# A change to a kernel

A Trainium2 kernel in raw Bass. Each change is traced through the code before it is run; then its result is given, and at the end why.

## The inputs

From the reference program:

~~~python
D_MODEL = 1024
BATCH = 1
SEQ = 512
DEPTH = 2
DEC_BATCH = 8
DEC_SEQ = 4
PAST_LEN = 2048
PAGE_SIZE = 128
N_META = 16
BLOCK = 128
META_PAD = BLOCK - N_META
CHUNK_A = 128
CHUNK_C = 64
H_A = 4
DK_A = 128
DV_A = 128
H_B = 8
DH_B = 64
H_C = 4
DK_C = 128
DV_C = 256
GATE_RANK = 16
GATE_TAU = 16.0
SB_BIAS_INIT = -6.5
D_FF = 4 * D_MODEL
N_EVEN = (DEPTH + 1) // 2
N_ODD = DEPTH // 2
MIX_EVEN = H_A * DV_A + H_B * DH_B
MIX_ODD = H_C * DV_C
EVEN_SPLITS = (H_A * DK_A, H_A * DK_A, H_A * DV_A, H_A * DV_A, H_A, H_A, H_B * DH_B, H_B * DH_B, H_B * DH_B)
ODD_SPLITS = (H_C * DK_C, H_C * DK_C, H_C * DV_C, H_C * DV_C, GATE_RANK)
EVEN_IN = sum(EVEN_SPLITS)
ODD_IN = sum(ODD_SPLITS)
EPS = 1e-6
kernel_name = "hybrid_mlstm_stickbreak_gla_decode_step"
f32 = jnp.float32
_drawn_inputs = setup_inputs
def setup_inputs(seed: int = 0) -> dict:
    key = jax.random.key(seed)
    ks = jax.random.split(key, 24)
    n_pages = PAST_LEN // PAGE_SIZE
    n_pool = (DEC_BATCH * n_pages * 5) // 4
    nrm = jax.random.normal
    page_table = jax.random.permutation(ks[8], n_pool)[:DEC_BATCH * n_pages].reshape(DEC_BATCH, n_pages).astype(jnp.int32)
    b_gate_even = jnp.concatenate([0.1 * nrm(ks[12], (N_EVEN, H_A)), 3.0 + 0.1 * nrm(ks[13], (N_EVEN, H_A))], axis=-1)
    return {
        "x_prompt": nrm(ks[0], (BATCH, SEQ, D_MODEL), f32),
        "x_sample": nrm(ks[1], (DEC_BATCH, DEC_SEQ, D_MODEL), f32),
        "cache_sb_k": nrm(ks[2], (N_EVEN, n_pool, PAGE_SIZE, H_B, DH_B), f32),
        "cache_sb_v": nrm(ks[3], (N_EVEN, n_pool, PAGE_SIZE, H_B, DH_B), f32),
        "state_mlstm_c": nrm(ks[4], (N_EVEN, DEC_BATCH, H_A, DK_A, DV_A), f32),
        "state_mlstm_n": nrm(ks[5], (N_EVEN, DEC_BATCH, H_A, DK_A), f32),
        "state_mlstm_m": nrm(ks[6], (N_EVEN, DEC_BATCH, H_A), f32),
        "state_gla_s": 0.1 * nrm(ks[7], (N_ODD, DEC_BATCH, H_C, DK_C, DV_C), f32),
        "page_table": page_table,
        "meta_tokens": nrm(ks[9], (N_META, D_MODEL), f32),
        "norm_gains": 1.0 + 0.02 * nrm(ks[10], (DEPTH, 4, D_MODEL), f32),
        "w_in_even": nrm(ks[11], (N_EVEN, D_MODEL, EVEN_IN), f32) * D_MODEL ** -0.5,
        "b_gate_even": b_gate_even,
        "b_sb_even": SB_BIAS_INIT + 0.3 * nrm(ks[23], (N_EVEN, H_B), f32),
        "g_head_even": 1.0 + 0.02 * nrm(ks[14], (N_EVEN, H_A * DV_A), f32),
        "w_out_even": nrm(ks[15], (N_EVEN, MIX_EVEN, D_MODEL), f32) * MIX_EVEN ** -0.5,
        "w_in_odd": nrm(ks[16], (N_ODD, D_MODEL, ODD_IN), f32) * D_MODEL ** -0.5,
        "w_gate_up_odd": nrm(ks[17], (N_ODD, GATE_RANK, H_C * DK_C), f32) * GATE_RANK ** -0.5,
        "b_gate_up_odd": 0.1 * nrm(ks[18], (N_ODD, H_C * DK_C), f32),
        "g_head_odd": 1.0 + 0.02 * nrm(ks[19], (N_ODD, H_C * DV_C), f32),
        "w_out_odd": nrm(ks[20], (N_ODD, MIX_ODD, D_MODEL), f32) * MIX_ODD ** -0.5,
        "w_up": nrm(ks[21], (DEPTH, D_MODEL, D_FF), f32) * D_MODEL ** -0.5,
        "w_down": nrm(ks[22], (DEPTH, D_FF, D_MODEL), f32) * D_FF ** -0.5,
    }
def setup_inputs(seed=0):
    import zlib
    import numpy as np
    out = dict(_drawn_inputs(seed))
    spreads = {}
    factors = {}
    for name, (base, spread) in spreads.items():
        noise = np.random.default_rng([zlib.crc32(name.encode()), seed]).standard_normal(out[name].shape)
        drawn = base * np.exp(spread * noise) if base else spread * noise
        out[name] = __import__('jax').numpy.asarray(drawn.astype(out[name].dtype))
    for name, factor in factors.items():
        out[name] = (out[name] * factor).astype(out[name].dtype)
    return out
~~~

## The kernel

This version passes the check below. Parts that the changes do not touch are left out, as marked.

~~~python
from contextlib import ExitStack
import numpy as np
import concourse.bass as bass
from concourse import mybir
D = 1024
P = 128
KB = D // P
SEQ, N_META, DEC_B, DEC_T = 512, 16, 8, 4
N_SAMP = DEC_B * DEC_T
N_TOK = SEQ + N_SAMP + N_META
HALF = N_TOK // 2
N_TILE = SEQ // P
SAMP0, META0 = SEQ, SEQ + N_SAMP
T4 = N_SAMP + N_META
H_A, H_B, H_C = 4, 8, 4
DH_B = 64
DV_C = 256
N_PAGES = 16
D_FF = 4 * D
EPS = 1e-6
N_EVEN_BLK = 28
QA, KA, VA, OA, QB, KBB, VB = range(0, 28, 4)
N_ODD_BLK = 24
QC, KC, VC, RC = 0, 4, 8, 16
SLAB_TILES = 16
SLAB = SLAB_TILES * P
MLP_GROUPS = D_FF // 512
S_EVEN, S_OUT, S_MLP, S_ODD = 14, 4, 4 * MLP_GROUPS, 12
# ... lines 29 to 67 left out
class Own:
    def __init__(self, eng, sem):
        self.eng, self.sem, self.n, self.loop, self.per = eng, sem, 0, 0, 0
    def link(self, ins):
        self.n += 1
        ins.then_inc(self.sem, 1)
        self.eng.wait_ge(self.sem, self.loop + self.n)
    def start(self, i, per):
        self.loop, self.per, self.n0 = i * per, per, self.n
    def end(self, trips):
        assert self.n - self.n0 == self.per, f"steps per iteration: {self.n - self.n0}"
        self.n, self.loop = self.n0 + trips * self.per, 0
def build(nc, x, weights, w_gate, w_gdn, w_gup, k_cache, v_cache, pages, c_in, gla_in, m_in, gains, g_even, g_odd,
# ... lines 81 to 85 left out
    with ctx:
        sbuf0 = (nc.sbuf_base + 63) // 64 * 64
        def at(name, off, shape, dt=f32):
            return nc.alloc_sbuf_tensor_at(name, shape, dt, offset=sbuf0 + off)
        def sem(name):
            return ctx.enter_context(nc.semaphore(name))
        ROW = N_TOK * 4
        o_hT = 0
        o_M = o_hT + KB * ROW
        o_xn = o_M + 24 * ROW
        o_raw = o_xn + KB * ROW
        o_hi = o_raw + 2 * SLAB * 4
        o_lo = o_hi + 2 * SLAB * 4
# ... lines 99 to 110 left out
        pj = at("pj", o_pj, [P, N_EVEN_BLK, N_TOK])
# ... lines 112 to 120 left out
        bsr = at("bsr", o_s + 384, [P, 32])
# ... lines 122 to 125 left out
        ptab = at("ptab", o_s + 640, [1, P], i32)
# ... lines 127 to 130 left out
        ones = cst[:, C_ONE:C_ONE + P]
        after = cst[:, C_U:C_U + P]
        strict = cst[:, C_SBM:C_SBM + P]
        ps = ctx.enter_context(nc.psum_tensor("ps", [P, 8, 512], f32))
# ... lines 135 to 139 left out
        ext = at("ext", o, [H_A, 3, DEC_B, 5]); o += 512
# ... lines 141 to 155 left out
        hx = at("hx", o, [P, 5, P + 1]); o += 2624
        hn = at("hn", o, [P, 5, P]); o += 2560
        kwm = at("kwm", o, [N_SAMP, DEC_B, P]); o += 4096
        so = at("so", o_s + 1184, [P, N_TOK])
# ... lines 160 to 180 stand in the diff
        z = at("z", o, [P, WA]); o += 4 * WA
        lz = at("lz", o, [P, WA]); o += 4 * WA
        sp = at("sp", o, [P, WA]); o += 4 * WA
        qz = at("qz", o, [P, 2, N_TOK]); o += 2 * ROW
        assert o <= o_pj + 16 * ROW
        o = o_xn
# ... lines 187 to 192 stand in the diff
        own = None
# ... lines 194 to 200 stand in the diff
        def expv(act, out, in_, **k):
            return act.activation(out, in_, ACT.Exp, **k)
        RAW = [sem("raw0"), sem("raw1")]
        CREDIT = 16
        def load_pairs(sp_, first, last):
            with sp_.Fori(first // 2, last // 2) as i:
                for par in range(2):
                    sp_.wait_ge(S["lo"], i * 2 + (par + 1))
                    sp_.dma_start(raw[:, par], weights[bass.ds(i * 2 + par, 1), :, :, :]
# ... lines 210 to 213 left out
        def split_lo(dve, half_s, par):
            dve.wait_ge(S["hi"], half_s * 2 + (par + 1))
            dve.tensor_tensor(wlo[:, par], raw[:, par], whi[:, par].bitcast(f32), ALU.subtract).then_inc(S["lo"], 1)
        def product(pe, out, par, t, hi, lo, first, last):
            pe.matmul(out, whi[:, par, t, :], hi, start=first, stop=False)
            pe.matmul(out, whi[:, par, t, :], lo, start=False, stop=False)
            return pe.matmul(out, wlo[:, par, t, :], hi, start=False, stop=last)
        NS = {"even": S_EVEN, "out0": S_OUT, "odd": S_ODD, "out1": S_OUT}
        PJ0 = {"even": 0, "out0": S_EVEN, "odd": S_EVEN + S_OUT, "out1": S_EVEN + S_OUT + S_ODD}
        COLS = [slice(0, HALF), slice(HALF, N_TOK)]
        def proj_pe(pe, name):
            s0, n0 = SLAB0[name], PJ0[name]
            with pe.Fori(0, NS[name] // 2) as i:
                for par in range(2):
                    pe.wait_ge(S["lo"], i * 2 + (s0 + par + 3))
                    for f in range(2):
                        for h in range(2):
                            bank = 4 * par + 2 * f + h
                            pe.wait_ge(S[("pj_act", "pj_dve")[h]], i * 4 + (2 * n0 + 2 * par + f + 1 + CREDIT - 4))
# ... lines 233 to 235 left out
                            mm.then_inc(S["pj_done"], 1)
        def proj_act(act, name):
            s0, n0 = SLAB0[name], PJ0[name]
            with act.Fori(0, NS[name] // 2) as i:
                for par in range(2):
                    act.wait_ge(S["pj_done"], i * 8 + (4 * (n0 + par) + CREDIT))
                    split_hi(act, i + (s0 + par + 1) // 2, 1 - par)
                    for f in range(2):
                        act.wait_ge(S["pj_done"], i * 8 + (4 * (n0 + par) + 2 * f + 1 + CREDIT))
                        act.activation(pj[:, bass.ds(i * 4 + (2 * par + f), 1), COLS[0]], ps[:, 4 * par + 2 * f, 0:HALF],
                                       ACT.Copy).then_inc(S["pj_act"], 1)
        def proj_dve(dve, name):
            s0, n0 = SLAB0[name], PJ0[name]
            with dve.Fori(0, NS[name] // 2) as i:
                for par in range(2):
                    split_lo(dve, i + (s0 + par + 1) // 2, 1 - par)
                    for f in range(2):
                        dve.wait_ge(S["pj_done"], i * 8 + (4 * (n0 + par) + 2 * f + 2 + CREDIT))
                        dve.tensor_copy(pj[:, bass.ds(i * 4 + (2 * par + f), 1), COLS[1]],
                                        ps[:, 4 * par + 2 * f + 1, 0:HALF]).then_inc(S["pj_dve"], 1)
        def pj_all(eng, name):
            n = 2 * (PJ0[name] + NS[name]) + CREDIT
            eng.wait_ge(S["pj_act"], n)
            eng.wait_ge(S["pj_dve"], n)
        def mlp_pe(pe, L):
            s0, d0, u0 = SLAB0[f"mlp{L}"], 128 * L + CREDIT, 64 * L
            with pe.Fori(0, MLP_GROUPS) as g:
                for par in range(2):
                    pe.wait_ge(S["lo"], g * 4 + (s0 + par + 3))
                    for f in range(2):
                        for h in range(2):
                            j = 4 * par + 2 * f + h
                            pe.wait_ge(S["d_dve"], g * 16 + (d0 - 8 + j + 1))
# ... lines 269 to 272 left out
                for par in range(2):
                    pe.wait_ge(S["lo"], g * 4 + (s0 + par + 5))
                    for h in range(2):
                        if par == 0:
                            pe.wait_ge(S["u_lo"], g * 8 + (u0 + 9 + h))
                        for d in range(4):
# ... lines 279 to 281 left out
                            else:
                                pe.wait_ge(S["d_dve"], g * 16 + (d0 + j + 1))
# ... lines 284 to 287 left out
        def mlp_act(act, L):
            s0, d0, u0 = SLAB0[f"mlp{L}"], 128 * L + CREDIT, 64 * L
            def group(g, last=False):
                for par in range(2):
# ... lines 292 to 296 left out
                    for f in range(2):
                        for h in range(2):
                            j = 4 * par + 2 * f + h
                            act.wait_ge(S["up_done"], g * 8 + (u0 + j + 1))
                            act.wait_ge(S["u_lo"], g * 8 + (u0 + j + 1))
# ... lines 302 to 335 left out
                            dve.tensor_tensor(y, ps[:, 4 * h + d, 0:HALF], y, ALU.add).then_inc(S["d_dve"], 1)
# ... lines 337 to 363 left out
        def prenorm_dve(dve, n, L, g, q):
            for h in range(2):
                dve.wait_ge(S["n_rs"], 2 * n + h + 1)
                for k in range(KB):
                    ins = dve.scalar_tensor_tensor(xn[:, k, COLS[h]], hT[:, k, COLS[h]], gn[:, L, g, k:k + 1],
# ... lines 369 to 376 left out
        def postnorm_dve(dve, n, L, g):
            for h in range(2):
                dve.wait_ge(S["n_rs"], 2 * n + h + 1)
                for k in range(KB):
                    ins = dve.scalar_tensor_tensor(xn[:, k, COLS[h]], pj[:, k, COLS[h]], gn[:, L, g, k:k + 1],
# ... lines 382 to 543 left out
        def mlstm_act(act):
            with act.Fori(0, H_A) as i:
                act.wait_ge(S["m_cp"], i + 1)
                act.activation(so[:, :], pj[:, bass.ds(i + OA, 1), :].rearrange("p a n -> p (a n)"), ACT.Exp, scale=-1.0).then_inc(S["m_a"], 1)
# ... lines 548 to 550 left out
                act.activation(so[:, :], so[:, :], ACT.Exp, scale=-1.0).then_inc(S["m_so"], 1)
# ... lines 552 to 557 left out
                for c in range(5):
                    ins = act.activation(sT[:, 0:P], hn[:, c, :], ACT.Square, accum_out=ssq[:, c:c + 1])
                    ins.then_inc(S["m_sq"], 1)
# ... lines 561 to 563 left out
                act.activation(rs5[:, :], rs5[:, :], ACT.Exp, scale=-0.5).then_inc(S["m_rs"], 1)
# ... lines 565 to 613 left out
        def new_pe(pe):
# ... lines 615 to 621 left out
            pe.matmul(ps[0:N_SAMP, 5, 0:256], after[0:N_SAMP, 0:N_SAMP], spn[:, :], start=True, stop=True).then_inc(S["d_A"], 1)
# ... lines 623 to 626 left out
        def softplus_act(act, src, dst, s, k0):
            act.activation(dst, src, ACT.Abs).then_inc(s, 1)
            act.wait_ge(s, k0 + 1)
            act.activation(dst, dst, ACT.Exp, scale=-1.0).then_inc(s, 1)
            act.wait_ge(s, k0 + 2)
            n = dst.shape[0]
            return act.activation(dst, dst, ACT.Ln, bias=one[0:n, 0:1])
        def new_act(act):
            act.wait_ge(S["d_zs"], 1)
            softplus_act(act, zn[:, :], ln_[:, :], S["a_x"], 0).then_inc(S["d_l"], 1)
            act.wait_ge(S["d_t"], 1)
            act.activation(zn[:, :], zn[:, :], ACT.Exp).then_inc(S["d_e"], 1)
        def new_dve(dve):
            own.link(dve.memset(qbd[:, :, :, :], 0.0))
            for r, c in ((0, 0), (64, 4)):
                ins = dve.tensor_copy(qbd[r:r + 64, :, :, c:c + 4],
# ... lines 643 to 645 left out
            ins.then_inc(S["d_q"], 1)
# ... lines 647 to 650 left out
            v4 = lambda a: a.rearrange("p (s h t) -> p s h t", h=2, t=DEC_T)
            for p in range(4):
                ins = dve.scalar_tensor_tensor(v3(col(zn, p)), v3(ps[0:N_SAMP, 5, 64 * p:64 * p + 64]), DH_B ** -0.5,
                                               bsr[0:N_SAMP, 8 * p:8 * p + 8].rearrange("p (o c) -> p o c", o=1)
                                               .to_broadcast([N_SAMP, DEC_B, 8]), ALU.mult, ALU.add)
            ins.then_inc(S["d_zs"], 1)
            dve.wait_ge(S["d_l"], 1)
            own.link(dve.scalar_tensor_tensor(spn[:, :], zn[:, :], 0.0, ln_[:, :], ALU.max, ALU.add))
            own.link(dve.scalar_tensor_tensor(zn[:, :], zn[:, :], 0.0, ln_[:, :], ALU.min, ALU.subtract))
            msk = cst[0:N_SAMP, C_NEWM:C_NEWM + N_SAMP].rearrange("p (s o t) -> p s o t", o=1, t=DEC_T)\
                .to_broadcast([N_SAMP, DEC_B, 2, DEC_T])
            for p in range(4):
                ins = dve.tensor_tensor(v4(col(spn, p)), v4(col(spn, p)), msk, ALU.mult)
            ins.then_inc(S["d_sp"], 1)
            dve.wait_ge(S["d_A"], 1)
            dve.tensor_tensor(zn[:, :], zn[:, :], ps[0:N_SAMP, 5, 0:256], ALU.subtract).then_inc(S["d_t"], 1)
            dve.wait_ge(S["d_e"], 1)
            for p in range(4):
                ins = dve.tensor_tensor(v4(col(zn, p)), v4(col(zn, p)), msk, ALU.mult)
# ... lines 670 to 749 stand in the diff
        META = slice(WZ, WZ + SEQ)
        METAQ = slice(WZ + SEQ, WA)
        def pair_dve(dve, i):
            blk = lambda b: pj[:, bass.ds(i + b, 1), :].rearrange("p a n -> p (a n)")
            dve.memset(qz[:, :, :], 0.0)
            dve.tensor_copy(bh[:, :], bsb[:, bass.ds(i * 2, 2)])
            own.link(dve.tensor_copy(kP[:, :], blk(KBB)))
            dve.tensor_copy(vF[:, :], blk(VB))
            for j in range(2):
                r = 64 * j
                ins = dve.tensor_copy(qz[r:r + 64, j, :], pj[r:r + 64, bass.ds(i + QB, 1), :].rearrange("p a n -> p (a n)"))
                if j == 0:
                    own.link(ins)
            ins.then_inc(S["a_in"], 1)
            dve.wait_ge(S["v_tr"], i + 1)
            dve.tensor_copy(vP[:, 0:4, :], ps[:, 4, :].rearrange("p (c n) -> p c n", n=P))
            dve.tensor_copy(vP[0:N_META, 4, :], ps[0:N_META, 2, 384:512]).then_inc(S["v_ev"], 1)
        def pz_pe(pe, i, j):
            if j == 0:
                pe.wait_ge(S["a_in"], i + 1)
                for c in range(4):
                    pe.transpose(ps[:, 4, P * c:P * c + P], vF[:, P * c:P * c + P], ident)
# ... lines 772 to 778 stand in the diff
            pe.matmul(ps[0:N_META, 3, 0:SEQ], kP[:, META0:N_TOK], qz[:, j, 0:SEQ], start=True, stop=True)
            pe.matmul(ps[0:N_META, 1, 384:400], kP[:, META0:N_TOK], qz[:, j, META0:N_TOK], start=True, stop=True)\
              .then_inc(S["a_z"], 1)
        def pz_act(act, i, j):
            act.wait_ge(S["a_z"], i * 2 + (j + 1))
            if j == 1:
                act.wait_ge(S["a_w"], i * 2 + 1)
            c = DH_B ** -0.5
            for dst, src in ((z[:, 0:512], ps[:, 0, :]), (z[:, 512:896], ps[:, 1, 0:384]), (z[:, 896:WZ], ps[:, 2, 0:384])):
                ins = act.activation(dst, src, ACT.Identity, scale=c, bias=bh[:, j:j + 1])
# ... lines 789 to 794 stand in the diff
        FULL = [(slice(0, P), slice(0, WZ)), (slice(0, N_META), slice(WZ, WA))]
        def diag_mask(dve, buf):
            for k in range(4):
                dve.tensor_tensor(buf[:, KOFF[k]:KOFF[k] + P], buf[:, KOFF[k]:KOFF[k] + P], strict, ALU.mult)
            return dve.tensor_tensor(buf[0:N_META, METAQ], buf[0:N_META, METAQ], strict[0:N_META, 0:N_META], ALU.mult)
        def psp_dve(dve, i, j):
            dve.wait_ge(S["a_l"], i * 2 + (j + 1))
            for r, c in FULL:
                own.link(dve.scalar_tensor_tensor(sp[r, c], z[r, c], 0.0, lz[r, c], ALU.max, ALU.add))
                own.link(dve.scalar_tensor_tensor(z[r, c], z[r, c], 0.0, lz[r, c], ALU.min, ALU.subtract))
            diag_mask(dve, sp).then_inc(S["a_sp"], 1)
        def suffixes_pe(pe, i, j):
            pe.wait_ge(S["a_sp"], i * 2 + (j + 1))
            for k in range(4):
                b, c = ZB[k]
                pe.matmul(ps[:, b, c:c + WID[k]], after, sp[:, KOFF[k]:KOFF[k] + WID[k]], start=True, stop=k == 3)
                for l in range(k + 1, 4):
                    o_ = P * (l - k)
                    pe.matmul(ps[:, b, c + o_:c + WID[k]], ones, sp[:, KOFF[l]:KOFF[l] + WID[l]], start=False, stop=l == 3)
            pe.matmul(ps[0:N_META, 3, 0:SEQ], after[0:N_META, 0:N_META], sp[0:N_META, META], start=True, stop=False)
            for l in range(4):
                pe.matmul(ps[0:N_META, 3, P * l:SEQ], ones[:, 0:N_META], sp[:, KOFF[l]:KOFF[l] + WID[l]],
                          start=False, stop=l == 3)
            pe.matmul(ps[0:N_META, 1, 384:400], after[0:N_META, 0:N_META], sp[0:N_META, METAQ], start=True, stop=True)\
              .then_inc(S["a_A"], 1)
        def psub_dve(dve, i, j):
            dve.wait_ge(S["a_A"], i * 2 + (j + 1))
            for dst, src in (((slice(0, P), slice(0, 512)), ps[:, 0, :]), ((slice(0, P), slice(512, 896)), ps[:, 1, 0:384]),
                             ((slice(0, P), slice(896, WZ)), ps[:, 2, 0:384]), ((slice(0, N_META), META), ps[0:N_META, 3, :]),
                             ((slice(0, N_META), METAQ), ps[0:N_META, 1, 384:400])):
                ins = dve.tensor_tensor(lz[dst], z[dst], src, ALU.subtract)
            ins.then_inc(S["a_t"], 1)
        def pexp_act(act, i, j):
            act.wait_ge(S["a_t"], i * 2 + (j + 1))
            for r, c in FULL:
                ins = act.activation(lz[r, c], lz[r, c], ACT.Exp)
            ins.then_inc(S["a_e"], 1)
        def pmask_dve(dve, i, j):
            dve.wait_ge(S["a_e"], i * 2 + (j + 1))
            diag_mask(dve, lz).then_inc(S["a_w"], 1)
        def pv_prompt_pe(pe, i, j):
            pe.wait_ge(S["a_w"], i * 2 + (j + 1))
            if j == 1:
                pe.wait_ge(S["a_o"], i * 2 + 1)
            pe.matmul(ps[:, 4, :], vP[0:N_META, 4, :], lz[0:N_META, META], start=True, stop=False)
            for k in range(4):
                pe.matmul(ps[:, 4, P * k:SEQ], vP[:, k, :], lz[:, KOFF[k]:KOFF[k] + WID[k]], start=False, stop=k == 3)
            pe.matmul(ps[:, 2, 384:400], vP[0:N_META, 4, :], lz[0:N_META, METAQ], start=True, stop=True).then_inc(S["a_v"], 1)
        def pout_dve(dve, i, j):
            dve.wait_ge(S["a_v"], i * 2 + (j + 1))
            r = slice(64 * j, 64 * j + 64)
# ... lines 846 to 900 stand in the diff
        cum = at("cum", o_M + 12 * ROW, [P, H_C, N_TOK])
        o = o_M + 16 * ROW
        AT = at("AT", o, [P, 5, H_C, P]); o += 5 * H_C * P * 4
        sfin = at("sfin", o, [P, H_C, DV_C])
# ... lines 905 to 908 left out
        assert o <= o_xn
        o = o_M + 8 * ROW
# ... lines 911 to 954 left out
        def lgate_act(act):
# ... lines 956 to 958 left out
            for h in range(H_C):
                for k in range(2):
                    ins = act.activation(cum[:, h, COLS[k]], ps[:, 2 * h + k, 0:HALF], ACT.Identity, scale=-1.0,
                                         bias=nbg[:, h:h + 1])
            ins.then_inc(S["g_a"], 1)
            act.wait_ge(S["g_a"], 1)
            softplus_act(act, flat(cum[:, :, :]), flat(E[:, :, :]), S["g_a"], 1).then_inc(S["g_l"], 1)
            for l, w in enumerate(LEVELS[:-1]):
                act.wait_ge(S["g_ex"], l + 1)
                e = E[:, :, 0:SEQ] if w > 8 else E[:, :, :]
                act.activation(e, e, ACT.Exp, scale=1.0 / TAU).then_inc(S["g_E"], 1)
            act.wait_ge(S["g_x"], 7)
            act.activation(E[:, :, :], cum[:, :, :], ACT.Exp, scale=-1.0 / TAU).then_inc(S["g_E"], 1)
            act.wait_ge(S["g_ex"], 8)
            act.activation(E[:, :, :], E[:, :, :], ACT.Exp, scale=1.0 / TAU).then_inc(S["g_E"], 1)
            for a, b, c in ((0, 4, cum[:, :, P - 1:SEQ:P]), (4, 12, cum[:, :, SAMP0 + DEC_T - 1:META0:DEC_T]),
                            (12, 13, cum[:, :, N_TOK - 1:N_TOK])):
                act.activation(el[:, :, a:b], c, ACT.Exp, scale=-1.0 / TAU).then_inc(S["g_el"], 1)
        def level_dve(dve, l):
# ... lines 978 to 994 left out
            dve.tensor_tensor(sl(E[:, :, :], hi), r, sl(cum[:, :, :], hi), ALU.subtract).then_inc(S["g_ex"], 1)
# ... lines 996 to 1058 left out
        def gla_dve(dve):
            with dve.Fori(0, H_C // 2) as i:
                own.start(i, 20)
                for j in range(2):
# ... lines 1063 to 1071 left out
                    dve.tensor_copy(gqm[:, :].rearrange("p (s c) -> p s c", c=52)[:, :, 0:4],
                                    gq[:, SAMP0:META0].rearrange("p (s t) -> p s t", t=DEC_T)).then_inc(S["h_cp"], 1)
# ... lines 1074 to 1079 left out
                    dve.tensor_tensor(gkm[:, :, :], KT[0:N_SAMP, 4:5, :].to_broadcast([N_SAMP, DEC_B, P]),
                                      cst[0:N_SAMP, C_SEQM:C_SEQM + DEC_B].rearrange("p (s o) -> p s o", o=1)
                                      .to_broadcast([N_SAMP, DEC_B, P]), ALU.mult).then_inc(S["h_kv"], 1)
# ... lines 1083 to 1088 left out
                    dve.tensor_copy(sfin[:, bass.ds(hd, 1), :], Ss[:, 4:5, :]).then_inc(S["h_S"], 1)
                    dve.wait_ge(S["h_t4"], n)
                    for s in range(DEC_B):
                        b, o_ = SKV[s]
                        ins = dve.scalar_tensor_tensor(s0b[:, j, s, :], s0b[:, j, s, :], elh[:, 4 + s:5 + s],
                                                       ps[:, b, o_:o_ + DV_C], ALU.mult, ALU.add)
                    ins.then_inc(S["h_s0"], 1)
                    dve.wait_ge(S["h_rs"], n)
                    for c in range(4):
                        ins = dve.tensor_scalar(on[:, c, :], ps[:, 4 + c // 2, (c % 2) * DV_C:(c % 2 + 1) * DV_C],
# ... lines 1099 to 1104 left out
                    for b in range(2):
# ... lines 1106 to 1108 left out
                        ins = dve.scalar_tensor_tensor(blk[:, SEQ:N_TOK], ps[:, 0, T4 * b:T4 * b + T4], gos[:, b:b + 1],
                                                       sr[:, b, SEQ:N_TOK], ALU.mult, ALU.mult)
                    ins.then_inc(S["h_mix"], 1)
# ... lines 1112 to 1114 left out
        def gla_act(act):
            with act.Fori(0, H_C // 2) as i:
                for j in range(2):
# ... lines 1118 to 1120 left out
                    act.activation(sr[:, :, :], rr, ACT.Exp, scale=-1.0).then_inc(S["h_a"], 1)
# ... lines 1122 to 1124 left out
                    act.activation(sr[:, :, :], sr[:, :, :], ACT.Exp, scale=-1.0).then_inc(S["h_sg"], 1)
# ... lines 1126 to 1133 left out
                    act.activation(grs[:, :], grs[:, :], ACT.Exp, scale=-0.5).then_inc(S["h_rs"], 1)
# ... lines 1135 to 1177 left out
        SLD = [sem("sld0"), sem("sld1")]
# ... lines 1179 to 1181 left out
        def _(sp_):
            for half in range(2):
                sp_.dma_start(hT[:, 4 * half:4 * half + 4, :], x[:, 4 * half:4 * half + 4, :]).then_inc(S["xld"], 16)
            for dst, src in ((cst[:, :], const), (gn[:, :, :, :], gains), (gev[:, :], g_even), (god[:, :], g_odd),
                             (bgu[:, :], b_gup), (bsb[:, :], b_sb), (bsr[:, :], b_sbrow), (bg[:, :], b_gate),
                             (ptab[:, :], pages), (mst[:, :], m_in), (wg[:, :, :], w_gate)):
# ... lines 1188 to 1195 stand in the diff
        def _(pool):
            pool.wait_ge(S["pj_done"], 4 * S_EVEN + CREDIT)
            pool.dma_start(rows[:, R_RST, :], reset[0:H_A, :]).then_inc(S["rst"], 16)
            pool.dma_start(c0[:, :, :, :], c_in).then_inc(S["c0ld"], 16)
            pool.wait_ge(S["pj_act"], 2 * S_EVEN + CREDIT)
            pool.wait_ge(S["pj_dve"], 2 * S_EVEN + CREDIT)
            for b in range(2):
                pool.dma_start(kv_out[:, 4 * b:4 * b + 4, :], pj[:, KBB + 4 * b:KBB + 4 * b + 4, :]).then_inc(S["out"], 16)
# ... lines 1204 to 1210 left out
            pool.sem_inc(S["scr_free"], 2)
# ... lines 1212 to 1214 left out
            pool.wait_ge(S["pj_done"], 4 * (PJ0["odd"] + S_ODD) + CREDIT)
# ... lines 1216 to 1226 left out
            pool.dma_start(s_prompt.rearrange("h p n -> p h n"), sfin[:, :, :]).then_inc(S["sst"], 16)
            pool.wait_ge(S["sst"], 16 * (H_C + 1))
            pool.sem_inc(S["sfree"], 1)
            pool.wait_ge(S["n_h"], 8)
            pool.dma_start(y_out, hT[:, :, :]).then_inc(S["out"], 16)
# ... lines 1232 to 1238 stand in the diff
            gates_pe(pe)
            pe.wait_ge(S["n_lo"], 2)
            proj_pe(pe, "even")
            rows_pe(pe)
            mlstm_pe(pe)
# ... lines 1244 to 1261 left out
            norm_pe(pe, 5)
            norm_pe(pe, 6)
            pe.wait_ge(S["n_lo"], 12)
            mlp_pe(pe, 1)
# ... lines 1266 to 1271 stand in the diff
            split_hi(act, 0, 0)
            norm_act(act, 0, hT, split=0)
            gates_act(act)
            proj_act(act, "even")
            rows_act(act)
            mlstm_act(act)
# ... lines 1278 to 1284 stand in the diff
            norm_act(act, 1, pj[:, 0:8, :])
            act.wait_ge(S["n_h"], 2)
            norm_act(act, 2, hT, split=1)
            mlp_act(act, 0)
            act.wait_ge(S["d_dve"], 128 + CREDIT)
            norm_act(act, 3, pj[:, 0:8, :])
# ... lines 1291 to 1301 left out
            norm_act(act, 5, pj[:, 0:8, :])
# ... lines 1303 to 1305 left out
            act.wait_ge(S["d_dve"], 256 + CREDIT)
            norm_act(act, 7, pj[:, 0:8, :])
        @block.vector
        def _(dve):
# ... lines 1310 to 1321 left out
            dve.wait_ge(S["scr_free"], 2)
# ... lines 1323 to 1410 left out
~~~

## The check

Each version is built for the chip and then run in the instruction-level simulator with its race detector on. The run must end, and the outputs must be finite and agree with the reference within bounds. A version can fail by a data race, a semaphore race, a deadlock, NaN or inf, wrong values, a read of memory that it has not written, or a refusal by the build. The simulator fills memory that was never written with NaN and refuses most reads of bytes that still belong to an earlier tile. The race detector takes semaphore waits and drains, with what follows from them, as order. Queue order serves between TensorE's matmuls and transposes, except in the row-tile case below; on another engine it does not order a compute instruction's write after an earlier compute instruction's read, whatever the distance. It also counts as data races, when nothing orders them, two engines on one PSUM bank and 32-partition quadrant, reads included; two matmuls from different row tiles of one tiling mode into one bank and quadrant; and two Pool instructions in which different Q7 cores both read or both write the same 16 partitions, the cores being counted from each operand's start partition. A wait on an engine's compute instruction covers its earlier compute instructions. Most reads of SBUF or PSUM bytes last written under another tensor's name are refused, padding included.

## Change 1, to the kernel above

~~~diff
--- before.py
+++ after.py
@@ -160,21 +160,22 @@
         cfin = at("cfin", o, [P, H_A, P + 1]); o += 2080
         assert o <= o_xn
         c0 = at("c0", o_xn, [P, H_A, DEC_B, P + 1])
-        o = o_M
-        kbuf = at("kbuf", o, [P, 2, 4, 4, P]); o += 16384
-        vbuf = at("vbuf", o, [P, 2, 4, 512]); o += 16384
+        PG = N_PAGES // 4
+        GB = PG * 4 * P * 4
+        ROWN = 4 * DEC_B
+        kbuf = [at(f"kbuf{g}", (o_hi + GB, o_lo + GB, o_M, o_M + GB)[g], [P, PG, 4, P]) for g in range(4)]
+        vbuf = [at(f"vbuf{g}", o_M + (2 + g) * GB, [P, PG, 4 * P]) for g in range(4)]
+        o = o_M + 6 * GB
         qbd = at("qbd", o, [P, 4, DEC_B, 8]); o += 1024
-        zg = at("zg", o, [P, 2, P]); o += 1024
-        lg = at("lg", o, [P, 2, P]); o += 1024
-        sg = at("sg", o, [P, 2, P]); o += 1024
-        ssg = at("ssg", o, [P, 2, P]); o += 1024
-        acc = at("acc", o, [P, 32]); o += 128
         zn = at("zn", o, [N_SAMP, 256]); o += 1024
         ln_ = at("ln_", o, [N_SAMP, 256]); o += 1024
         spn = at("spn", o, [N_SAMP, 256]); o += 1024
+        assert o <= o_xn
+        o = o_raw
+        zg = at("zg", o, [P, N_PAGES, ROWN]); o += 2048
+        lg = at("lg", o, [P, 2, N_PAGES, ROWN]); o += 4096
         osn = at("osn", o, [P, 256]); o += 1024
-        vnew = at("vnew", o, [N_SAMP, 4, P]); o += 2048
-        assert o <= o_xn
+        assert o <= o_raw + SLAB * 4
         o = o_pj + 4 * ROW
         WZ = 1280
         WA = WZ + SEQ + N_META
@@ -187,6 +188,10 @@
         kP = at("kP", o, [P, N_TOK]); o += ROW
         vF = at("vF", o, [P, N_TOK]); o += ROW
         vP = at("vP", o, [P, 5, P]); o += 2560
+        vnew = at("vnew", o, [N_SAMP, 4, P]); o += 2048
+        sg = at("sg", o, [P, ROWN, 1 + N_PAGES]); o += 2176
+        ssg = at("ssg", o, [P, ROWN, 1 + N_PAGES]); o += 2176
+        smk = at("smk", o, [P, ROWN, 1 + N_PAGES]); o += 2176
         bh = at("bh", o, [P, 2]); o += 32
         assert o <= o_raw
         KOFF = [0, 512, 896, 1152]
@@ -194,7 +199,7 @@
         NAMES = """scr_free mout xld cld out hi lo used pj_done pj_act pj_dve gate gate_ev up_done dn_done
             u_act u_hi u_lo d_dve n_sq n_ss n_rs n_xn n_hi n_lo n_h dve act rst rows1 rows2 gt gts_ok
             m_cp m_tr m_bc m_qk m_si m_kv m_qm m_D m_so m_S m_kvs m_in m_C m_it m_hn m_rs m_y m_yt m_end
-            a_in a_q a_z a_l a_sp a_A a_t a_w a_v a_o b_pt kv0 kv1 kv_used b_z b_zs b_l b_sp b_A b_t b_w b_pv b_ev
+            a_in a_q a_z a_l a_sp a_A a_t a_w a_v a_o b_pt k_used v_used b_z b_zs b_l b_sp b_A b_t b_w b_pv b_ev
             v_tr v_ev r_a r_e c0ld m_a m_sq d_q d_z d_sp d_A d_w d_o d_zs d_l d_t d_e a_x a_x2 a_e b_x wgl gd_ps gd_ok g_lg g_nb g_a g_l g_ex g_E g_el g_x g_p g_c grst h_cp h_tr h_kv h_kvs h_S h_t4 h_s0 h_rs h_y h_yt h_mix h_a h_sg h_o h_q h_b sst sfree
             """.split()
         S = {n: sem(n) for n in NAMES}
@@ -670,80 +675,88 @@
             ins.then_inc(S["d_w"], 1)
             dve.wait_ge(S["d_o"], 1)
             own.link(dve.tensor_copy(osn[:, :], ps[:, 7, 0:256]))
-        def load_pages(sp_):
-            with sp_.Fori(0, DEC_B // 2) as i:
-                for k in range(8):
-                    sp_.wait_ge(S["kv_used"], i * 8 + (k + 1))
-                    for a in range(4):
-                        at_ = (k // 4) * N_PAGES + 4 * (3 - k % 4) + a
-                        page = sp_.value_load(ptab[0:1, bass.ds(i * (2 * N_PAGES) + at_, 1)], min_val=0, max_val=N_POOL - 1)
-                        sp_.dma_start(kbuf[:, k % 2, a, :, :].rearrange("p b n -> p (b n)"),
-                                      k_cache[bass.ds(page, 1), :, :].rearrange("a p n -> (a p) n")).then_inc(KV[k % 2], 16)
-                        sp_.dma_start(vbuf[:, k % 2, a, :],
-                                      v_cache[bass.ds(page, 1), :, :].rearrange("a p n -> (a p) n")).then_inc(KV[k % 2], 16)
-        KV = [S["kv0"], S["kv1"]]
+        KLD = [sem(f"kld{g}") for g in range(4)]
+        VLD = [sem(f"vld{g}") for g in range(4)]
         N_POOL = k_cache.shape[0]
-        def qk_pe(pe, i, k):
-            pe.wait_ge(KV[k % 2], i * 512 + 128 * (k // 2 + 1))
-            if k >= 2:
-                pe.wait_ge(S["b_t"], i * 8 + (k - 1))
-            for a in range(4):
-                for p in range(4):
-                    mm = pe.matmul(ps[:, 5 + k % 2, 32 * a + 8 * p:32 * a + 8 * p + 8], kbuf[:, k % 2, a, p, :],
-                                   qbd[:, p, bass.ds(i * 2 + k // 4, 1), :].rearrange("p s c -> p (s c)"), start=True, stop=True)
-            mm.then_inc(S["b_z"], 1)
-        def suffix_pe(pe, i, k):
-            pe.wait_ge(S["b_sp"], i * 8 + (k + 1))
-            pe.matmul(ps[:, 5 + k % 2, P:2 * P], after, sg[:, k % 2, :], start=True, stop=False)
-            pe.matmul(ps[:, 5 + k % 2, P:2 * P], ones, ssg[:, k % 2, :], start=False, stop=True).then_inc(S["b_A"], 1)
-        def pv_pe(pe, i, k):
-            pe.wait_ge(S["b_w"], i * 8 + (k + 1))
-            if k == 4:
-                pe.wait_ge(S["b_ev"], i * 2 + 1)
-            for a in range(4):
-                for p in range(4):
-                    mm = pe.matmul(ps[:, 7, 8 * p:8 * p + 8], vbuf[:, k % 2, a, P * p:P * p + P],
-                                   lg[:, k % 2, 32 * a + 8 * p:32 * a + 8 * p + 8], start=(k % 4, a, p) == (0, 0, 0),
-                                   stop=(k % 4, a, p) == (3, 3, 3), skip_group_check=True)
-            mm.then_inc(S["kv_used"], 1)
-        def page_act(act, i, k):
-            act.wait_ge(S["b_zs"], i * 8 + (k + 1))
-            softplus_act(act, zg[:, k % 2, :], lg[:, k % 2, :], S["b_x"], i * 16 + 2 * k).then_inc(S["b_l"], 1)
-        def page_exp(act, i, k):
-            act.wait_ge(S["b_t"], i * 8 + (k + 1))
-            act.activation(lg[:, k % 2, :], lg[:, k % 2, :], ACT.Exp).then_inc(S["b_w"], 1)
-        def page_dve(dve, i, k):
-            q = k % 2
-            if k % 4 == 0:
-                own.link(dve.memset(acc[:, :], 0.0))
-                own.link(dve.tensor_copy(acc[0:N_SAMP, :].rearrange("p (b c) -> p b c", c=8),
-                                         spn[:, :].rearrange("p (b s c) -> p b s c", s=DEC_B, c=8)
-                                         [:, :, bass.ds(i * 2 + k // 4, 1), :].rearrange("p b s c -> p b (s c)")))
-            dve.wait_ge(S["b_z"], i * 8 + (k + 1))
-            dve.scalar_tensor_tensor(zg[:, q, :].rearrange("p (a c) -> p a c", c=32),
-                                     ps[:, 5 + q, 0:P].rearrange("p (a c) -> p a c", c=32), DH_B ** -0.5,
-                                     bsr[:, :].rearrange("p (o c) -> p o c", o=1).to_broadcast([P, 4, 32]),
+        def load_group(sp_, cache, buf, ready, used, i, u, g):
+            for a in range(PG):
+                at_ = u * N_PAGES + N_PAGES - 1 - (PG * g + a)
+                page = sp_.value_load(ptab[0:1, bass.ds(i * (2 * N_PAGES) + at_, 1)], min_val=0, max_val=N_POOL - 1)
+                if a == 0:
+                    sp_.wait_ge(S[used], i * 8 + (4 * u + g + 1))
+                sp_.dma_start(buf[g][:, a].rearrange("p b n -> p (b n)") if buf is kbuf else buf[g][:, a],
+                              cache[bass.ds(page, 1), :, :].rearrange("a p n -> (a p) n")).then_inc(ready[g], 16)
+        def load_k(sp_, i, u, g):
+            load_group(sp_, k_cache, kbuf, KLD, "k_used", i, u, g)
+        def load_v(sp_, i, u, g):
+            load_group(sp_, v_cache, vbuf, VLD, "v_used", i, u, g)
+        def load_step(sp_, i, u, last=False):
+            for half in range(2):
+                for g in (2 * half, 2 * half + 1):
+                    if not last:
+                        load_k(sp_, i, u + 1, g)
+                for g in (2 * half, 2 * half + 1):
+                    load_v(sp_, i, u, g)
+        def qk_pe(pe, i, u):
+            for g in range(4):
+                pe.wait_ge(KLD[g], i * 128 + 64 * (u + 1))
+                for a in range(PG):
+                    for p in range(4):
+                        c = ROWN * (PG * g + a) + 8 * p
+                        mm = pe.matmul(ps[:, 5, c:c + 8], kbuf[g][:, a, p, :],
+                                       qbd[:, p, bass.ds(i * 2 + u, 1), :].rearrange("p s c -> p (s c)"),
+                                       start=True, stop=True)
+                mm.then_inc(S["k_used"], 1)
+        def suffix_pe(pe, i, u):
+            pe.wait_ge(S["b_sp"], i * 2 + (u + 1))
+            out = ps[:, 6, :].rearrange("p (c a) -> p c a", a=N_PAGES)
+            pe.matmul(out, after, sg[:, :, 1:1 + N_PAGES], start=True, stop=False)
+            pe.matmul(out, ones, ssg[:, :, 0:N_PAGES], start=False, stop=True).then_inc(S["b_A"], 1)
+        def pv_pe(pe, i, u, half):
+            if half == 0:
+                pe.wait_ge(S["b_w"], i * 2 + (u + 1))
+                pe.wait_ge(S["b_ev"], i * 2 + (u + 1))
+            for g in (2 * half, 2 * half + 1):
+                pe.wait_ge(VLD[g], i * 128 + 64 * (u + 1))
+                for a in range(PG):
+                    for p in range(4):
+                        mm = pe.matmul(ps[:, 7, 8 * p:8 * p + 8], vbuf[g][:, a, P * p:P * p + P],
+                                       lg[:, u % 2, PG * g + a, 8 * p:8 * p + 8], start=(g, a, p) == (0, 0, 0),
+                                       stop=(g, a, p) == (3, PG - 1, 3), skip_group_check=True)
+                mm.then_inc(S["v_used"], 1)
+        def page_act(act, i, u):
+            act.wait_ge(S["b_zs"], i * 2 + (u + 1))
+            if u:
+                act.wait_ge(S["v_used"], i * 8 + 4 * u)
+            softplus_act(act, zg[:, :, :], lg[:, u % 2], S["b_x"], i * 4 + 2 * u).then_inc(S["b_l"], 1)
+        def page_exp(act, i, u):
+            act.wait_ge(S["b_t"], i * 2 + (u + 1))
+            act.activation(lg[:, u % 2], lg[:, u % 2], ACT.Exp).then_inc(S["b_w"], 1)
+        def page_z_dve(dve, i, u):
+            dve.wait_ge(S["k_used"], i * 8 + (4 * u + 8))
+            dve.scalar_tensor_tensor(zg[:, :, :], ps[:, 5, :].rearrange("p (a c) -> p a c", c=ROWN), DH_B ** -0.5,
+                                     bsr[:, :].rearrange("p (o c) -> p o c", o=1).to_broadcast([P, N_PAGES, ROWN]),
                                      ALU.mult, ALU.add).then_inc(S["b_zs"], 1)
-            dve.wait_ge(S["b_l"], i * 8 + (k + 1))
-            own.link(dve.scalar_tensor_tensor(sg[:, q, :], zg[:, q, :], 0.0, lg[:, q, :], ALU.max, ALU.add))
-            dve.scalar_tensor_tensor(zg[:, q, :], zg[:, q, :], 0.0, lg[:, q, :], ALU.min, ALU.subtract)
-            pg = lambda b, a: b[:, q, 32 * a:32 * a + 32]
-            own.link(dve.tensor_copy(pg(ssg, 3), acc[:, :]))
-            for a in (3, 2, 1):
-                own.link(dve.tensor_tensor(pg(ssg, a - 1), pg(ssg, a), pg(sg, a), ALU.add))
-            dve.tensor_tensor(acc[:, :], pg(ssg, 0), pg(sg, 0), ALU.add).then_inc(S["b_sp"], 1)
-            dve.wait_ge(S["b_sp"], i * 8 + (k + 1))
-        def page_sub(dve, i, k):
-            q = k % 2
-            dve.wait_ge(S["b_A"], i * 8 + (k + 1))
-            dve.tensor_tensor(lg[:, q, :], zg[:, q, :], ps[:, 5 + q, P:2 * P], ALU.subtract).then_inc(S["b_t"], 1)
-        def page_out(dve, i, k):
-            dve.wait_ge(S["kv_used"], i * 8 + (k + 3))
+            dve.tensor_copy(sg[0:N_SAMP, :, 0:1].rearrange("p (b c) o -> p b (c o)", c=8),
+                            spn[:, :].rearrange("p (b s c) -> p b s c", s=DEC_B, c=8)
+                            [:, :, bass.ds(i * 2 + u, 1), :].rearrange("p b s c -> p b (s c)"))
+            dve.wait_ge(S["b_l"], i * 2 + (u + 1))
+            own.link(dve.scalar_tensor_tensor(sg[:, :, 1:].rearrange("p c a -> p a c"), zg[:, :, :], 0.0, lg[:, u % 2],
+                                              ALU.max, ALU.add))
+            f2 = lambda a: a[:, :, :].rearrange("p c a -> p (c a)")
+            dve.tensor_tensor_scan(f2(ssg), f2(smk), f2(sg), 0.0, ALU.mult, ALU.add).then_inc(S["b_sp"], 1)
+            dve.scalar_tensor_tensor(zg[:, :, :], zg[:, :, :], 0.0, lg[:, u % 2], ALU.min, ALU.subtract)
+        def page_sub(dve, i, u):
+            dve.wait_ge(S["b_A"], i * 2 + (u + 1))
+            dve.tensor_tensor(lg[:, u % 2], zg[:, :, :], ps[:, 6, :].rearrange("p (c a) -> p a c", a=N_PAGES), ALU.subtract)\
+               .then_inc(S["b_t"], 1)
+        def page_out(dve, i, u):
+            dve.wait_ge(S["v_used"], i * 8 + (4 * u + 8))
             for r, c in ((0, 0), (64, 4)):
-                ins = dve.tensor_tensor(pj[r:r + 64, QB:QB + 4, bass.ds(i * (2 * DEC_T) + (SAMP0 + DEC_T * (k // 4)), DEC_T)],
+                ins = dve.tensor_tensor(pj[r:r + 64, QB:QB + 4, bass.ds(i * (2 * DEC_T) + (SAMP0 + DEC_T * u), DEC_T)],
                                         ps[r:r + 64, 7, 0:32].rearrange("p (b c) -> p b c", c=8)[:, :, c:c + 4],
                                         osn[r:r + 64, :].rearrange("p (b s c) -> p b s c", s=DEC_B, c=8)
-                                        [:, :, bass.ds(i * 2 + k // 4, 1), c:c + 4].rearrange("p b s c -> p b (s c)"), ALU.add)
+                                        [:, :, bass.ds(i * 2 + u, 1), c:c + 4].rearrange("p b s c -> p b (s c)"), ALU.add)
             ins.then_inc(S["b_ev"], 1)
         WID = [SEQ - P * k for k in range(4)]
         ZB = [(0, 0), (1, 0), (2, 0), (2, 256)]
@@ -772,7 +785,7 @@
                 pe.transpose(ps[0:N_META, 2, 384:512], vF[:, META0:N_TOK], ident).then_inc(S["v_tr"], 1)
                 pe.wait_ge(S["v_ev"], i + 1)
             else:
-                pe.wait_ge(S["a_t"], i * 2 + 1)
+                pe.wait_ge(S["a_o"], i * 2 + 1)
             for k in range(4):
                 b, c = ZB[k]
                 pe.matmul(ps[:, b, c:c + WID[k]], kP[:, P * k:P * k + P], qz[:, j, P * k:SEQ], start=True, stop=True)
@@ -789,6 +802,7 @@
             for dst, src in ((z[0:N_META, META], ps[0:N_META, 3, :]), (z[0:N_META, METAQ], ps[0:N_META, 1, 384:400])):
                 ins = act.activation(dst, src, ACT.Identity, scale=c, bias=bh[0:N_META, j:j + 1])
             ins.then_inc(S["a_x2"], 1)
+        def psoft_act(act, i, j):
             act.wait_ge(S["a_x2"], i * 10 + (5 * j + 1))
             softplus_act(act, z[:, 0:WZ], lz[:, 0:WZ], S["a_x2"], i * 10 + (5 * j + 1))
             softplus_act(act, z[0:N_META, WZ:WA], lz[0:N_META, WZ:WA], S["a_x2"], i * 10 + (5 * j + 3)).then_inc(S["a_l"], 1)
@@ -846,55 +860,57 @@
             blk = pj[r, bass.ds(i + QB, 1), :].rearrange("p a n -> p (a n)")
             dve.tensor_scalar(blk[:, 0:SEQ], ps[r, 4, :], 1.0, None, ALU.mult)
             dve.tensor_scalar(blk[:, META0:N_TOK], ps[r, 2, 384:400], 1.0, None, ALU.mult).then_inc(S["a_o"], 1)
+        def turns(eng, step, own_steps=None):
+            with eng.Fori(0, 3) as i:
+                if own_steps:
+                    own.start(i, own_steps)
+                for u in range(2):
+                    step(i, u, False)
+                if own_steps:
+                    own.end(3)
+            for u in range(2):
+                step(3, u, u == 1)
+        def load_pages(sp_):
+            turns(sp_, lambda i, u, last: load_step(sp_, i, u, last))
         def attn_pe(pe):
-            with pe.Fori(0, 4) as i:
-                for k in range(8):
-                    qk_pe(pe, i, k)
-                    if k:
-                        pv_pe(pe, i, k - 1)
-                    j = k // 4
-                    if k % 4 == 0:
-                        pz_pe(pe, i, j)
-                    if k % 4 == 2:
-                        suffixes_pe(pe, i, j)
-                    suffix_pe(pe, i, k)
-                    if k % 4 == 3:
-                        pv_prompt_pe(pe, i, j)
-                pv_pe(pe, i, 7)
+            def step(i, u, last):
+                pz_pe(pe, i, u)
+                suffix_pe(pe, i, u)
+                if not last:
+                    qk_pe(pe, i, u + 1)
+                pv_pe(pe, i, u, 0)
+                suffixes_pe(pe, i, u)
+                pv_pe(pe, i, u, 1)
+                pv_prompt_pe(pe, i, u)
+            qk_pe(pe, 0, 0)
+            turns(pe, step)
         def attn_act(act):
-            with act.Fori(0, 4) as i:
-                for k in range(8):
-                    j = k // 4
-                    if k:
-                        page_exp(act, i, k - 1)
-                    page_act(act, i, k)
-                    if k % 4 == 0:
-                        pz_act(act, i, j)
-                    if k % 4 == 2:
-                        pexp_act(act, i, j)
-                page_exp(act, i, 7)
+            def step(i, u, last):
+                pz_act(act, i, u)
+                page_exp(act, i, u)
+                psoft_act(act, i, u)
+                if not last:
+                    page_act(act, i, u + 1)
+                pexp_act(act, i, u)
+            page_act(act, 0, 0)
+            turns(act, step)
         def attn_dve(dve):
-            with dve.Fori(0, 4) as i:
-                own.start(i, 54)
-                for k in range(8):
-                    j = k // 4
-                    if k == 0:
-                        pair_dve(dve, i)
-                    if k:
-                        page_sub(dve, i, k - 1)
-                    page_dve(dve, i, k)
-                    if k == 4:
-                        page_out(dve, i, 3)
-                    if k % 4 == 1:
-                        psp_dve(dve, i, j)
-                    if k % 4 == 2:
-                        psub_dve(dve, i, j)
-                    if k % 4 == 3:
-                        pmask_dve(dve, i, j)
-                        pout_dve(dve, i, j)
-                page_sub(dve, i, 7)
-                page_out(dve, i, 7)
-                own.end(4)
+            def step(i, u, last):
+                if u == 0:
+                    pair_dve(dve, i)
+                page_sub(dve, i, u)
+                psp_dve(dve, i, u)
+                if not last:
+                    page_z_dve(dve, i, u + 1)
+                psub_dve(dve, i, u)
+                pmask_dve(dve, i, u)
+                pout_dve(dve, i, u)
+                page_out(dve, i, u)
+            dve.memset(sg[:, :, 0:1], 0.0)
+            own.link(dve.memset(smk[:, :, :], 1.0))
+            own.link(dve.memset(smk[:, :, 0:1], 0.0))
+            page_z_dve(dve, 0, 0)
+            turns(dve, step, 12)
         LEVELS = [64, 32, 16, 8, 4, 2, 1, 0]
         X = [at("X0", o_M, [P, H_C, N_TOK]), at("X1", o_M + 4 * ROW, [P, H_C, N_TOK])]
         E = at("E", o_M + 8 * ROW, [P, H_C, N_TOK])
@@ -1188,8 +1204,13 @@
                 sp_.dma_start(dst, src).then_inc(S["cld"], 16)
             load_pairs(sp_, 0, SLAB0["out0"] + 2)
             sp_.wait_ge(S["cld"], 16 * N_CONST)
-            sp_.wait_ge(S["scr_free"], 1)
+            sp_.wait_ge(S["pj_done"], 4 * S_EVEN + CREDIT)
+            for g in range(4):
+                if g == 2:
+                    sp_.wait_ge(S["scr_free"], 1)
+                load_k(sp_, 0, 0, g)
             load_pages(sp_)
+            sp_.wait_ge(S["b_ev"], 9)
             load_pairs(sp_, SLAB0["out0"] + 2, N_SLABS)
             sp_.wait_ge(S["out"], 16 * N_OUT)
         @block.gpsimd
@@ -1232,7 +1253,7 @@
         @block.tensor
         def _(pe):
             for name, n in (("lo", 2), ("pj_done", CREDIT), ("pj_act", CREDIT), ("pj_dve", CREDIT), ("dn_done", CREDIT),
-                            ("d_dve", CREDIT), ("u_lo", 2), ("kv_used", 2)):
+                            ("d_dve", CREDIT), ("u_lo", 2), ("k_used", 4), ("v_used", 4), ("b_ev", 1)):
                 pe.sem_inc(S[name], n)
             pe.wait_ge(S["cld"], 16 * N_CONST)
             norm_pe(pe, 0)
@@ -1266,6 +1287,7 @@
             norm_pe(pe, 7)
         @block.scalar
         def _(act):
+            act.preload_act_table_set("natural_log_exp_and_others")
             act.wait_ge(S["xld"], 32)
             act.wait_ge(S["cld"], 16 * N_CONST)
             act.wait_ge(S["rows1"], 1)
@@ -1278,7 +1300,7 @@
             new_act(act)
             attn_act(act)
             act.wait_ge(S["a_o"], 8)
-            act.wait_ge(S["b_ev"], 8)
+            act.wait_ge(S["b_ev"], 9)
             split_mix_act(act, 1, ((0, 0), (QB, 4)))
             proj_act(act, "out0")
             pj_all(act, "out0")
~~~

### Trace

1. The hunks in order:
 - Layout: `kbuf`/`vbuf` become four groups each, with kbuf0 at `o_hi + GB`, kbuf1 at `o_lo + GB`, the rest in `o_M`. `zg`, `lg`, `osn` go to `o_raw`. `vnew`, `sg`, `ssg`, `smk` go after `vP` at `o_xn`.
 - Names: `kv0`, `kv1`, `kv_used` go; `k_used`, `v_used`, `KLD`, `VLD` come.
 - Page routines: one sequence per step (16 pages, bank 5 scores, bank 6 suffixes, bank 7 output).
 - `pz_pe` waits `a_o` instead of `a_t`; `psoft_act` is split from `pz_act`.
 - The `attn_*` loops run through `turns`: three trips plus an unrolled pair.
 - SP prefetches K early and waits `b_ev` 9 before further weights.
 - Credits are `k_used` 4, `v_used` 4, `b_ev` 1. ACT preloads a table set and waits `b_ev` 9.

2. Space. GB = 4·4·128·4 = 8192. In `o_M`: 6·8192 + 1024 + 3·1024 = 53248, against 24·2240 = 53760: fits. At `o_raw`: 2048+4096+1024 = 7168 ≤ 8192. At `o_xn`: 2240+2240+2560+2048+3·2176+32 = 15648 ≤ 17920.

3. Is weight data still alive under the moved buffers? Slabs 0 to 15 load before attention. The last trip of `proj_act`/`proj_dve` "even" (i=6) splits slab 13 into half 1, then slab 14 into half 0. So `raw[:,0]` is spent, `raw[:,1]` holds slab 15, and `whi`/`wlo` half 0 hold slab 14, while half 1 holds slab 13, read by the last even matmuls. SP waits `pj_done` 4·14+16 = 72, which is all of them. Thus kbuf0 and kbuf1 overwrite dead bytes, and `zg`, `lg`, `osn` sit in the spent raw half.

4. Reuse afterwards. Slab 16 goes into `raw[:,0]` after `sp_.wait_ge(S["b_ev"], 9)`: credit 1 plus eight `page_out`. The last of those waits on the last `v_used`, so `lg`, `zg` and `osn` are finished. Slab 15 is split into half 1 by "out0" after attention; kbuf's last reads pass through `k_used` to `page_z_dve`, then `b_zs` to ACT. Both rewrite the bytes under their own names.

5. `vnew` now lies over `c0`, which Pool may still store. The DVE line `dve.wait_ge(S["scr_free"], 2)` is printed, but what Pool awaits before its `sem_inc`, and where `new_dve` stands, are left out. The old `kP` there needed some such guard too; nothing printed shows a fault.

6. Semaphore values, with n = 2i+u. `load_k` for step n waits `k_used` ≥ 4n+g+1: n=0 is met by the credit; n=1, g=0 needs 5, meaning group 0 of step 0 was read. `page_z_dve` waits 4n+8: 8, 12, ..., 36 at n=7, which is credit 4 plus 32. `KLD[g]` reaches 64 per step (four DMAs), and the wait is 64(n+1); u=2 gives 128i+192, correct. Each group has its own semaphore and the next load waits on its use, so no partial completion is mistaken for a full one. `v_used` and `VLD` follow the same arithmetic. `b_x` base i·4+2u = 2n matches two increments per call.

7. Page order: column 4g+a takes table entry 15−(4g+a). For i=2, u+1=2, the largest index is 64+47 = 111 < 128. Column 0 is the latest page. `ssg` scans [new, page 0, ...] with `smk` zero at the start of each 17-run, so `ssg[:, :, 0:16]` at a is new tokens plus later pages; `ones` sums partitions and `after` gives the within-page part. `sg` column 0 is zeroed on 128 partitions, then refreshed on 0:32. The values agree.

8. Could the cycle lock? Take step 0.
 - PE qk(0) needs only the prefetch. DVE page_z(0) and ACT page_act(0) give `b_sp`.
 - PE pz(0) needs `a_in` and `v_ev` from `pair_dve`; suffix(0) gives `b_A`; page_sub(0) gives `b_t`; page_exp gives `b_w`.
 - qk(1) needs K(1), whose loads need only qk(0).
 - DVE psp(0) needs psoft, which precedes page_act(1) on ACT. page_z(1) then needs qk(1) and page_act(1). page_act(1) needs `v_used` ≥ 4, the credit.
 - psub, pexp, pmask, pv_prompt, pout, page_out close the step.
 - pz(1) waits `a_o` 1, from pout(0), whose `a_v` was issued earlier on PE.
 The middle step n=3 has page_act(4) wait `v_used` 16, which pv(2) gave. The last step skips qk, page_z and K loads on all engines. No cycle.

9. PSUM. Is bank 5 overwritten while DVE reads it? qk(n+1) follows suffix(n), which waits `b_sp`, issued after the score read. Bank 6: suffix(n+1) follows page_z(n+1), itself after page_sub(n). Bank 7: pv(n) waits `b_ev` ≥ n+1. For pv only (0,0,0) starts; the other column groups find cleared bits and overwrite, as the Trainium skill's PSUM page allows for disjoint columns. Splitting pv around `suffixes_pe` touches other banks.

10. DVE with itself. The `zg` min write has no increment and follows the scan's `b_sp`, so `b_A` does not cover it. For n=0, `own.link` in `pair_dve` comes later on DVE and covers it. For n≥1, psub(n−1) raises `a_t`, ACT answers with `a_e`, and `pmask_dve` waits for that: covered. Then page_sub(n)'s read of `zg` against page_z(n+1)'s write: the four links in psp lie between. `sg` and `ssg` rewrites follow page_sub's `b_A` wait, so PE has read them.

11. `lz`: psoft(n) overwrites what pv_prompt(n−1) read. ACT waited `a_z` of pz(n), later on the PE queue, which covers it. `lg[:, n%2]`: page_act waits `v_used` 4n, meaning pv(n−2) is done. Slots alternate correctly, u=2 giving slot 0.

12. The `own.start(i, 12)` count: pair 2, then twice (psp 4 + page_z 1) = 12. `end(3)` carries 36 on, and the unrolled pair continues from there. The assertion holds.

13. Operand legality: the scan has two SBUF inputs at partition 0; score and suffix reads use one PSUM input each; a bank is exactly 512 fp32. The view `"p (b c) o -> p b (c o)"` merges a size-1 axis after stride 17; whether the builder accepts it, and `preload_act_table_set`, is not printed. Semaphores grow by seven net.

14. Weighing. No printed line yields an unordered access, cycle or wrong index. The riskiest new access is `page_sub` reading `zg` from an unsignalled write, closed by `dve.wait_ge(S["a_e"], ...)` in `pmask_dve`, and at the start by `own.link` in `pair_dve`. Remaining doubt lies with the hidden `scr_free` guard and the builder's view handling. The forecast is a pass.

Verdict before the run: it passes the check (chance of passing: 77 in 100).

### Result

The version passed the check.

## Why change 1 passed

A near version failed with a data race:

~~~text
PsumBankConflict: PSUM bank conflict (core 0): DVE READ(ps) and the earlier PE WRITE(ps) both use PSUM bank 2, partitions 0-31, and nothing orders them: the earlier instruction is PE instruction #1892 and engine DVE is only synchronized with PE instructions through #1888.
Prior Instruction I-3160 :  PE Matmult out=[dt.float32@ps_set+1280:[[4096, 128], [1, 128]]] in=[dt.float32@qz_119_set+944:[[1120, 128], [1, 128]], dt.float32@kP_120_set+384:[[560, 128], [1, 128]]] start_tensor_calc=True stop_tensor_calc=True tile_size=(128, 128) tile_position=(0, 0) 
[cut]
~~~

From that version to this one:

~~~diff
--- before.py
+++ after.py
@@ -786,5 +786,5 @@
                 pe.wait_ge(S["v_ev"], i + 1)
             else:
-                pe.wait_ge(S["a_t"], i * 2 + 1)
+                pe.wait_ge(S["a_o"], i * 2 + 1)
             for k in range(4):
                 b, c = ZB[k]
~~~

The weakest spot is bank 2. `pv_prompt_pe` leaves its meta output in `ps[:, 2, 384:400]`, and `pout_dve` reads it. On the PE queue the next score matmuls of `pz_pe` follow at once, and those for k=2 and k=3 write bank 2, columns 0:256 and 256:384. The columns are disjoint, but the bank is the same.

The near version waited only for `a_t`, which `psub_dve` raises before `pout_dve` runs. Its message names the write `ps+1280`, that is bank 2 column 256, with `qz` at 944 = 560 + 384: j=1, k=3. That is PE #1892, four after #1888, which is likely the matmul that raises `a_v`. The DVE read is likely the one in `pout_dve` for j=0; the message does not name it.

`pe.wait_ge(S["a_o"], i * 2 + 1)` holds `pz_pe` until that read is over. For j=0 the wait on `a_in` does the same, since `pair_dve` comes after the previous `pout_dve`.

The old kernel also waited for `a_t`, but `pv_pe(pe, i, 3)` stood before `pz_pe`. Its `b_w` wait follows `page_sub` 3, issued after `pout_dve`.

The rule, two engines on one bank and quadrant, is in the check and the message; the Trainium skill's PSUM page reports a hardware error for it. The near version on a chip: not run.

The trace in hindsight. The forecast was right. Step 8 came nearest to the deciding line: "pz(1) waits `a_o` 1, from pout(0)". It used the wait only to rule out a cycle. Step 9 examined banks 5, 6 and 7 and never bank 2, so the change from `a_t` to `a_o` went unexplained, and step 14 named `zg` as the riskiest access instead.

Recounts agree: 53248 of 53760 bytes, 15648 of 17920, 12 links, `k_used` ending at 36 (a credit of 4 and 32 uses), seven more semaphores.

Step 5 rested on left-out lines around `scr_free`, and step 13 left the merged view and `preload_act_table_set` open. The pass settles these for the build and the simulator only.

To carry over. When a reordered loop puts a TensorE write straight after a matmul whose result another engine still reads, list every bank both touch, with disjoint columns counted as the same bank, and check that the write waits for the reader's semaphore or for one that follows the read, and not only for an earlier one of the same engine.
